# A change to a kernel

A Trainium2 kernel in raw Bass. Each change is traced through the code before it is run; then its result is given, and at the end why.

## The inputs

From the reference program:

~~~python
D_MODEL = 1024
BATCH = 1
SEQ = 256
DEPTH = 2
HEAD_DIM = 64
ROPE_THETA = 10000.0
EPS = 1e-6
Q_BLOCK = 128
A_HEADS = 4
MOBA_BLOCK = 256
MOBA_TOPK = 3
B_HEADS = 8
B_KV_HEADS = 2
WINDOW = 128
C_HEADS = 4
C_HALF = HEAD_DIM // 2
N_BRANCH = 3
D_FF = 2816
CONV_W = 3
A_W = A_HEADS * HEAD_DIM
B_QW = B_HEADS * HEAD_DIM
B_KVW = B_KV_HEADS * HEAD_DIM
C_W = C_HEADS * HEAD_DIM
IN_SIZES = (A_W, A_W, A_W, B_QW, B_KVW, B_KVW, C_W, C_W, C_W, N_BRANCH * D_MODEL)
IN_COLS = sum(IN_SIZES)
SPLIT_POINTS = tuple(np.cumsum(IN_SIZES)[:-1].tolist())
DEPTH_2 = 4
N_MIXERS = 3
RET_HEADS = 4
RET_DK = D_MODEL // RET_HEADS
RET_DV = 2 * RET_DK
RET_CHUNK = 128
GN_EPS = 1e-5
LRU_WIDTH = (5 * D_MODEL) // 4
LRU_BLOCKS = 10
LRU_BLOCK_DIM = LRU_WIDTH // LRU_BLOCKS
CONV_WIDTH = 4
LRU_C = 8.0
MLA_HEADS = 8
MLA_NOPE = 128
MLA_ROPE = 64
MLA_V = 128
MLA_Q_RANK = 384
MLA_KV_RANK = 256
ATTN_BLOCK = 128
D_FF_2 = 4 * D_MODEL
ROPE_BASE = 10000.0
LN_EPS = 1e-5
RMS_EPS = 1e-6
def setup_inputs(seed=0):
    out = dict(first_inputs(seed))
    for name, value in second_inputs(seed + 1).items():
        if name != "x":
            out[name + "_2"] = value
    return out
def setup_inputs(seed=0):
    import zlib
    import numpy as np
    out = dict(_drawn_inputs(seed))
    spreads = {}
    factors = {'qn_a': 8.0,
     'kn_a': 8.0,
     'qn_b': 8.0,
     'kn_b': 8.0,
     'sinks': 7.847,
     'qn_c': 4.759,
     'kn_c': 4.295,
     'subln': 4.365,
     'mlp_norm': 3.463,
     'conv_b': 5.791,
     'ret_gn_g_2': 8.0,
     'lru_conv_b_2': 8.0,
     'lru_b_a_2': 8.0,
     'lru_b_x_2': 8.0,
     'mla_q_norm_2': 8.0,
     'mla_kv_norm_2': 8.0,
     'mla_w_uq_2': 3.663}
    for name, (base, spread) in spreads.items():
        noise = np.random.default_rng([zlib.crc32(name.encode()), seed]).standard_normal(out[name].shape)
        drawn = base * np.exp(spread * noise) if base else spread * noise
        out[name] = __import__('jax').numpy.asarray(drawn.astype(out[name].dtype))
    for name, factor in factors.items():
        out[name] = (out[name] * factor).astype(out[name].dtype)
    return out
~~~

## The kernel

This version passes the check below. Parts that the changes do not touch are left out, as marked.

~~~python
from contextlib import ExitStack, contextmanager
import numpy as np
import concourse.bass as bass
from concourse import mybir
ALU = mybir.AluOpType
ACT = mybir.ActivationFunctionType
F32 = mybir.dt.float32
F32R = mybir.dt.float32r
I32 = mybir.dt.int32
AX = mybir.AxisListType.X
P = 128
S = 256
TT = S // P
D = 1024
DT = D // P
DEPTH = 2
ROWS_DMAS = 5 * DEPTH + 8
HD = 64
# ... lines 19 to 21 left out
A_H, B_H, B_KV, C_H = 4, 8, 2, 4
# ... lines 23 to 33 left out
NSLOT, SLOT = 3, 2048
AHEAD = 2
NBANK = 4
# ... lines 37 to 41 left out
C_SS64 = C_CC64 + TT * HD
C_CC32 = C_SS64 + TT * HD
# ... lines 44 to 54 left out
def shape_constants():
# ... lines 56 to 63 left out
    for dim, cc, ss in ((HD, C_CC64, C_SS64), (32, C_CC32, C_SS32)):
# ... lines 65 to 88 left out
class Count:
    def __init__(self, const):
        self.const, self.per = const, {}
    def at(self, turns, more=0):
        v = self.const + more
        for name, k in self.per.items():
            if k and name in turns:
                v = turns[name] * k + v
        return v
class Use:
    def __init__(self, r, uses, fills, weight, seq):
        self.r, self.uses, self.fills, self.weight, self.seq = r, Count(uses), Count(fills), weight, seq
        self.cols = SLOT
class Ring:
    def __init__(self, n):
        self.n, self.pos, self.uses, self.fills = n, 0, [0] * n, [0] * n
        self.made, self.named = [], {}
    def take(self, *key, weight=1):
        r = self.pos % self.n
        u = self.named[key] = Use(r, self.uses[r], self.fills[r], weight, len(self.made))
        self.made.append(u)
        self.pos += 1
        self.uses[r] += 1
# ... lines 112 to 116 left out
    def loop(self, name, times):
        pos, first, uses, fills = self.pos, len(self.made), list(self.uses), list(self.fills)
        yield
        du = [b - a for a, b in zip(uses, self.uses)]
        df = [b - a for a, b in zip(fills, self.fills)]
        for u in self.made[first:]:
            u.uses.per[name], u.fills.per[name] = du[u.r], df[u.r]
        self.uses = [a + times * b for a, b in zip(uses, du)]
        self.fills = [a + times * b for a, b in zip(fills, df)]
        self.pos = pos
def plan():
    slots, banks, tabs, his = Ring(NSLOT), Ring(NBANK), Ring(1), Ring(1)
    def both(name, times):
# ... lines 130 to 132 left out
        stack.enter_context(his.loop(name, times))
        return stack
    def bank(name, ns, hi=False):
        for n in ns:
            banks.take(name, n)
            if hi:
                his.take(name, n)
# ... lines 140 to 143 left out
    with both("L", DEPTH):
        bank("n1", range(4), True)
        for c in range(9):
            slot("w_in", [c])
            bank("qkv", [c])
        def gate(ns):
            for n in ns:
                slot("w_in", [9 + n])
                bank("g", [n])
        gate(range(4))
        bank("qk", range(7))
        gate([4])
        bank("s", range(4))
        gate([5])
        bank("s", range(4, 8))
        bank("pt", range(4))
        bank("y", [0])
        gate([6])
        bank("s", range(8, 12))
        bank("pt", range(4, 8))
        bank("y", [1])
        gate([7])
        bank("s", range(12, 16))
        bank("pt", range(8, 12))
# ... lines 168 to 184 stand in the diff
            his.take("merged", f)
        slot("w_out", range(4))
        bank("n2", range(4), True)
        def step(n):
            slot("up", [(n, 0), (n, 1)])
            bank("up", [(n, 0), (n, 1)])
            if n:
                slot("down", [n])
            his.take("hid", n)
        step(0)
        with both("it", 4):
            step(1)
            step(2)
        step(9)
        step(10)
# ... lines 200 to 204 left out
    def mlp(n):
        def step(s):
# ... lines 207 to 210 left out
            his.take(f"hid{n}", s)
# ... lines 212 to 247 left out
    for g in range(2):
        his.take("lru", g)
# ... lines 250 to 277 left out
    return slots, banks, tabs, his
def build(nc, I, out):
    slots, banks, tabs, his = plan()
    with ExitStack() as ctx:
# ... lines 282 to 303 left out
        bank = [ctx.enter_context(nc.psum_tensor(f"bank{r}", [P, 512], F32)) for r in range(NBANK)]
        acc = ctx.enter_context(nc.psum_tensor("acc", [P, TT, D], F32))
        def area(at, *shape):
            n = int(np.prod(shape))
            a = arena[:, at:at + n]
# ... lines 309 to 324 left out
        mt1 = area(0, 4, 512)
# ... lines 326 to 329 left out
        mrg = area(7936, 4, 512)
        gat = area(11264, 24, S)
        tmab = [area(13312 + i * 1280, TT, 640) for i in range(2)]
        y1 = xn
# ... lines 334 to 358 left out
        def parts(i, at, j, jat, *shape):
            n = int(np.prod(shape))
            return [spl[k][:, c:c + n].rearrange("p (a b) -> p a b", b=shape[-1]) if len(shape) == 2 else
                    spl[k][:, c:c + n].rearrange("p (a b c) -> p a b c", b=shape[1], c=shape[2])
                    for k, c in ((i, at), (j, jat))]
        hT = parts(0, 0, 0, 2048, DT, S)
        yT1 = parts(1, 0, 1, 2048, DT, S)
        mrgs = parts(0, 0, 0, 2048, DT, S)
        hid = parts(1, 0, 1, 1536, 3, 2, S)
        ryT = parts(0, 0, 1, 0, 16, S)
        lyT = parts(0, 0, 1, 0, LT, S)
        mkr = parts(1, 0, 1, 2048, DT, S)
        yT2 = parts(1, 0, 1, 2048, DT, S)
        def f32(a):
            return a.bitcast(F32)
        slot_full = [sem(f"slot_full{r}") for r in range(NSLOT)]
        slot_hi = [sem(f"slot_hi{r}") for r in range(NSLOT)]
        slot_lo = [sem(f"slot_lo{r}") for r in range(NSLOT)]
        slot_free = [sem(f"slot_free{r}") for r in range(NSLOT)]
        bank_full = [sem(f"bank_full{r}") for r in range(NBANK)]
# ... lines 379 to 385 stand in the diff
        V = {n: sem(n) for n in names}
        block = ctx.enter_context(nc.Block())
        def full(eng, u, turns):
            eng.wait_ge(bank_full[u.r], u.uses.at(turns, 1))
        class Splitter:
            def __init__(self, split):
                self.split, self.next, self.body = split, 0, None
            def upto(self, seq, turns, last=None):
                while self.next <= min(seq, len(slots.made) - 1 if last is None else last):
                    u, t = slots.made[self.next], turns
                    if self.body and self.next >= sum(self.body):
                        u, t = slots.made[self.next - self.body[1]], dict(turns, it=turns["it"] + 1)
                    self.split(u, t)
                    self.next += 1
            def ahead(self, u, turns, last=None):
                self.upto(u.seq + AHEAD, turns, last)
# ... lines 402 to 408 left out
        def evacuated(eng, u, turns):
            eng.wait_ge(bank_read[u.r], u.uses.at(turns, 2))
        @block.sync
        def _(sp):
            def load(u, turns, *moves):
                sp.wait_ge(slot_lo[u.r], u.uses.at(turns, 1))
                for dst, src in moves:
                    sp.dma_start(dst, src).then_inc(slot_full[u.r], 16)
            def columns(w, c, n=256, k=8):
                def at(r):
                    return (raw[r][:, 0:k * n].rearrange("p (k n) -> p k n", n=n),
                            w[:, bass.ds(c, n)].rearrange("(k p) n -> p k n", p=P))
                return at
            def rows(w, c):
                def at(r):
                    return (raw[r][:, :].rearrange("p (k n) -> p k n", n=D),
                            w[bass.ds(c, 2 * P), :].rearrange("(k p) n -> p k n", p=P))
                return at
# ... lines 427 to 429 left out
            with sp.Fori(0, DEPTH) as L:
# ... lines 431 to 433 left out
                for c in range(21):
                    put(slots["w_in", c], t, columns(of("w_in"), c * 256))
                put(slots["w_p", 0], t, rows(of("w_pa"), 0))
                put(slots["w_p", 1], t, rows(of("w_pb"), 0))
                put(slots["w_p", 2], t, rows(of("w_pb"), 256))
                put(slots["w_p", 3], t, rows(of("w_pc"), 0))
# ... lines 440 to 454 left out
            def layer_norm(n):
                u = tabs["ln", n]
                sp.wait_ge(V["tab_free"], u.uses.at(t, 1))
# ... lines 458 to 474 left out
            def retention(n):
# ... lines 476 to 479 left out
                sp.wait_ge(V["tab_free"], u.uses.at(t, 1))
# ... lines 481 to 519 left out
            sp.wait_ge(V["x_ready"], 13)
# ... lines 521 to 523 left out
        def _(pe):
# ... lines 525 to 539 left out
            def flush():
                while done:
                    pe.drain().then_inc(done.pop(0), 1)
            def wait(sem, value):
                flush()
                pe.wait_ge(sem, value)
            def arrived(u, turns):
                if u.cols:
                    pe.wait_ge(slot_lo[u.r], u.uses.at(turns, 2))
                else:
                    pe.wait_ge(slot_full[u.r], u.fills.at(turns, u.weight))
# ... lines 551 to 555 left out
            def open_bank(u, turns):
                pe.wait_ge(bank_read[u.r], u.uses.at(turns, 1))
# ... lines 558 to 578 left out
            def transposes(b, turns, src, f, nf=2):
                o, end = open_bank(b, turns)
                for j in range(nf):
                    for tt in range(TT):
                        mm(o[:, j * S + tt * P:j * S + (tt + 1) * P], src[:, tt, (f + j) * P:(f + j + 1) * P], None,
                           inc=end if (j, tt) == (nf - 1, TT - 1) else None, transpose=True)
# ... lines 585 to 594 left out
            def project(name, n, lhs, turns, ready):
                for c in range(n):
                    ready(c)
                    accumulate(slots[name, c], turns, lambda i: lhs[i][:, 2 * c:2 * c + 2, :], c == 0, c == n - 1,
                               V["acc_full"] if c == n - 1 else None)
# ... lines 600 to 604 left out
            def mlp_loop(turns, steps, step_up, down_name, hid0):
# ... lines 606 to 621 left out
                down(5 * steps + 1, turns, hid0 + 5 * steps + 1, V["acc_full"])
                flush()
            def norm_transposes(name, turns, count):
                for k in range(4):
                    if k == 0:
                        wait(V["xn_ready"], count)
                    transposes(banks[name, k], turns, xn, 2 * k)
            def in_sbuf(name, turns, keys=range(4)):
                flush()
                for k in keys:
                    evacuated(pe, banks[name, k], turns)
# ... lines 633 to 665 left out
            with pe.Fori(0, DEPTH) as L:
                t = {"L": L}
                norm_transposes("n1", t, L * 2 + 1)
                in_sbuf("n1", t)
                for c in range(9):
                    token_major(slots["w_in", c], banks["qkv", c], t)
                def gates(ns):
                    for n in ns:
                        two_tiles(slots["w_in", 9 + n], banks["g", n], t)
# ... lines 675 to 687 left out
                def probs(g, js, first):
                    if g < 3:
                        wait(V["probs"], L * 5 + (g + 1))
                    else:
                        wait(V["diff_ready"], L * 2 + (g - 2))
# ... lines 693 to 695 left out
                    in_sbuf("pt", t, js)
# ... lines 697 to 699 left out
                    for tt in range(TT):
                        for j in range(nh):
                            if g == 0:
                                c = V1A + j * HD
                            elif g < 3:
                                c = V1B + (g - 1) * HD
                            else:
                                c = V1C + ((g - 3) * 2 + j) * HD
                            weighted(o[:, (tt * nh + j) * HD:(tt * nh + j + 1) * HD], pt1[:, g % 2, j, :],
                                     lambda k, c=c: v1[:, k, c:c + HD], tt,
                                     end if (tt, j) == (1, nh - 1) else None)
                gates(range(4))
                wait(V["roped_ab"], L + 1)
                wait(V["roped_c"], L + 1)
                for i in range(7):
                    transposes(banks["qk", i], t, qkr, 2 * i, 2 if i < 6 else 1)
                gates([4])
                in_sbuf("qk", t, range(7))
                softmax_scores("s", range(4), t, pairs)
                gates([5])
                softmax_scores("s", range(4, 8), t, pairs)
                probs(0, [0, 1, 2, 3], 0)
                gates([6])
                softmax_scores("s", range(8, 12), t, pairs)
                probs(1, [4, 5, 6, 7], 4)
                gates([7])
                softmax_scores("s", range(12, 16), t, pairs)
# ... lines 727 to 742 stand in the diff
                        o, end = open_bank(banks["m", 4 * b + f], t)
                        for j in range(2):
                            for k in ks:
                                w, c = tall(slots["w_p", k // 2].r), (2 * f + j) * P
                                product(o[:, j * S:(j + 1) * S], lambda i: w[i][:, k % 2, c:c + P],
                                        lambda i: yT1[i][:, k, :], k == ks[0], k == ks[-1],
                                        end if (j, k) == (1, ks[-1]) else None)
                    for c in cs:
                        freed(slots["w_p", c])
                project("w_out", 4, mrgs, t, lambda c: wait(V["merged"], L * 4 + (c + 1)))
                norm_transposes("n2", t, L * 2 + 2)
                in_sbuf("n2", t)
                def up(s, turns):
                    for gv in range(2):
# ... lines 757 to 759 left out
            wait(V["x_ready"], 5)
            for k in range(4):
                transposes(banks["x0", k], t, x, 2 * k)
            in_sbuf("x0", t)
            def layer_norm(n):
                wait(V["x_ready"], 6 + n)
                for k in range(4):
                    transposes(banks["ln", (n, k)], t, x, 2 * k)
                in_sbuf("ln", t, [(n, k) for k in range(4)])
# ... lines 769 to 772 left out
            def retention(n):
# ... lines 774 to 778 left out
                wait(V["rot_out"], (8, 19)[n])
# ... lines 780 to 785 left out
                for c in range(8, 16):
                    evacuated(pe, banks[k + "w", c], t)
                for h in range(RH):
                    in_sbuf(k + "s", t, [h])
# ... lines 790 to 794 left out
                in_sbuf(k + "o", t, range(8))
                for i in range(8):
                    transposes(banks[k + "t", i], t, ro, 2 * i)
                project(k + "wo", 8, ryT, t, lambda c: wait(V["ry_ready"], 8 * n + c + 1))
# ... lines 799 to 807 left out
            for f in range(LT):
                in_sbuf("lw", t, [f // 2])
# ... lines 810 to 816 left out
            project("lwo", 5, lyT, t, lambda c: wait(V["lru_y"], 1 if c < 2 else 2))
# ... lines 818 to 835 left out
            wait(V["cn_ready"], 1)
            for i in range(3):
                transposes(banks["mc", i], t, mcn, 2 * i, 2 if i < 2 else 1)
            in_sbuf("mc", t, range(3))
# ... lines 840 to 877 left out
            wait(V["rot_out"], 11)
            in_sbuf("mq", t, range(4))
            in_sbuf("mkv", t, range(8))
            softmax_scores("ms", range(8), t, mla_pairs)
            for g in range(2):
                wait(V["mla_probs"], g + 1)
                for j in range(4):
                    prob_transposes("mp", banks["mp", 4 * g + j], t, sc2[:, g, j, :])
                in_sbuf("mp", t, range(4 * g, 4 * g + 4))
# ... lines 887 to 892 left out
            in_sbuf("my", t)
            for i in range(4):
                transposes(banks["mt", i], t, y2, 2 * i)
            in_sbuf("mt", t)
# ... lines 897 to 904 left out
        def col(a, n=1):
            return stat[:, a:a + n]
# ... lines 907 to 914 left out
        K_SSQ, K_VAR, K_STD, K_R = 8, 76, 144, 212
        Y_SSQ, Y_VAR, Y_STD, Y_R = 280, 288, 296, 304
# ... lines 917 to 922 left out
        def sm(g, k, tt=None, j=None):
# ... lines 924 to 953 left out
        def chunk_parts(c):
# ... lines 955 to 957 left out
            return [(i * n, n, o, at) for i, (o, at) in enumerate(where)]
        @block.scalar
        def _(act):
# ... lines 961 to 963 left out
            def split(u, turns):
                if u.cols:
                    act.wait_ge(slot_full[u.r], u.fills.at(turns, u.weight))
                    act.wait_ge(slot_free[u.r], u.uses.at(turns, 1))
# ... lines 968 to 979 left out
            for at, n, src in ((G_RET, 32, I["ret_gn_g_2"].rearrange("n (f p) -> (n f) p", p=P)),
# ... lines 981 to 987 left out
                act.dma_start(grow[at:at + n, :], src).then_inc(V["rows_loaded"], 16)
            for at, n, name in ((T_QA, 64, "qn_a"), (T_KA, 64, "kn_a"), (T_QB, 64, "qn_b"), (T_KB, 64, "kn_b"),
# ... lines 990 to 992 left out
                act.dma_start(tok[:, :, at:at + n], I[name].rearrange("(o l) d -> o l d", o=1)
# ... lines 994 to 998 left out
            def rms_norm(name, turns, count, gain, first):
                act.wait_ge(V["x_ready"], count)
# ... lines 1001 to 1005 left out
                for k in range(4):
# ... lines 1007 to 1012 left out
                    i.then_inc(V["hi_out"], 1)
            def exps(maxed, probs, g, turns, count, scale, sc, sink=False):
# ... lines 1015 to 1022 left out
                i.then_inc(V[probs], 1)
            def hi_part(name, k, o, turns):
                u = banks[name, k]
                full(act, u, turns)
                k = k if isinstance(k, int) else k[1]
                A(o[0][:, 2 * k:2 * k + 2, :], bank[u.r][:, :].rearrange("p (a s) -> p a s", s=S), ACT.Copy)\
                    .then_inc(V["hi_out"], 1)
            with act.Fori(0, DEPTH) as L:
# ... lines 1031 to 1033 left out
                rms_norm("n1", t, L * 2 + 1, PF_ATTN, slots["w_in", 0].seq)
                def squares(o, c, n, chunks):
                    for k in chunks:
                        evacuated(act, banks["qkv", k], t)
                    A(o, qk[:, :, c:c + n], ACT.Square).then_inc(V["qk_squared"], 1)
                for c in range(9):
                    weights.ahead(slots["w_in", c], t)
                    if c % 2 == 0:
                        u = banks["qkv", c]
                        full(act, u, t)
                        for c0, n, o, at in chunk_parts(c):
                            copy(o[:, :, at:at + n], bank[u.r][:, :].rearrange("p (t n) -> p t n", t=TT), u)
# ... lines 1046 to 1053 left out
                def gate(n):
                    weights.ahead(slots["w_in", 9 + n], t)
                    u = banks["g", n]
                    full(act, u, t)
                    copy(gat[:, 2 * n:2 * n + 2, :], bank[u.r][:, :].rearrange("p (a s) -> p a s", s=S), u,
                         func=ACT.Sigmoid)
                def turned(js, g):
                    for i, j in enumerate(js):
                        u = banks["pt", j]
                        full(act, u, t)
                        copy(pt1[:, g % 2, i, :], bank[u.r][:, 0:MAP], u)
                for n in range(4):
                    gate(n)
                for i in range(0, 7, 2):
                    u = banks["qk", i]
                    n = 2 if i < 6 else 1
                    full(act, u, t)
# ... lines 1071 to 1091 stand in the diff
                    weights.ahead(slots["w_out", c], t)
                rms_norm("n2", t, L * 2 + 2, PF_MLP, slots["up", (0, 0)].seq)
                last = slots["down", 11].seq
                def step(s, turns, n):
                    for gv in range(2):
                        weights.ahead(slots["up", (s, gv)], turns, last)
                        u = banks["up", (s, gv)]
                        full(act, u, turns)
                        for j in range(2):
                            f = gv * FFT + 2 * s + j
                            i = A(cgv[:, 2 * (s % 2) + j, gv, :], bank[u.r][:, j * S:(j + 1) * S], ACT.Identity,
                                  scale=feature(PF_CW + 4 * FFT + f, turns), bias=feature(PF_CB + f, turns))
                        i.then_inc(V["conv_scaled"], 1)
                        if gv:
                            evacuated(act, banks["up", (s, 0)], turns)
# ... lines 1107 to 1111 left out
                    A(hid[0][:, s % 2, :, :], hq[:, s % 2, :, :], ACT.Copy).then_inc(V["hi_out"], 1)
# ... lines 1113 to 1124 left out
            def turn_x(name, keys):
                for k in keys:
                    hi_part(name, k, hT, t)
# ... lines 1128 to 1132 left out
            def mlp(n):
                w1, w2 = f"w1_{n}", f"w2_{n}"
                def step(s, turns, used, n):
# ... lines 1136 to 1143 left out
                    A(hid[0][:, s % 3, :, :], hq[:, s % 3, :, :], ACT.Copy).then_inc(V["hi_out"], 1)
# ... lines 1145 to 1155 left out
            def retention(n):
# ... lines 1157 to 1173 left out
                for i in range(8):
                    evacuated(act, banks[k + "t", i], t)
                    A(ryT[0][:, 2 * i:2 * i + 2, :], rg[:, 2 * i:2 * i + 2, :], ACT.Copy).then_inc(V["hi_out"], 1)
# ... lines 1177 to 1215 left out
            for g in range(2):
                fs = slice(5 * g, 5 * g + 5)
                act.wait_ge(V["lru_product"], g + 1)
                A(lyT[0][:, fs, :], lr[:, fs, :], ACT.Copy).then_inc(V["hi_out"], 1)
# ... lines 1220 to 1229 left out
            for c in range(3):
                evacuated(act, banks["mw", c], t)
# ... lines 1232 to 1250 left out
            for i in range(4):
                hi_part("mt", i, yT2, t)
# ... lines 1253 to 1261 left out
        def _(dve):
            T, TS, TTO = nc.vector.tensor_copy, nc.vector.tensor_scalar, nc.vector.tensor_tensor
            STT, RED = nc.vector.scalar_tensor_tensor, nc.vector.tensor_reduce
            def d():
                dve.drain()
            def split(u, turns):
                if u.cols:
                    dve.wait_ge(slot_hi[u.r], u.uses.at(turns, 1))
                    TTO(wlo[u.r][:, 0:u.cols], raw[u.r][:, 0:u.cols], f32(whi[u.r][:, 0:u.cols]), ALU.subtract)\
                        .then_inc(slot_lo[u.r], 1)
            weights = Splitter(split)
            def lo_part(name, k, o, turns):
                u = banks[name, k]
                dve.wait_ge(V["hi_out"], his[name, k].uses.at(turns, 1))
                k = k if isinstance(k, int) else k[1]
                TTO(o[1][:, 2 * k:2 * k + 2, :], bank[u.r][:, :].rearrange("p (a s) -> p a s", s=S),
                    f32(o[0][:, 2 * k:2 * k + 2, :]), ALU.subtract).then_inc(bank_read[u.r], 1)
# ... lines 1279 to 1286 left out
            for i in range(4):
                TS(turn[:, i, :], ang[:, i, :], float(1 / (2 * np.pi)), 0.25 if i % 2 == 0 else 0.0, ALU.mult, ALU.add)
            d()
            magic = 1.5 * 2.0 ** 23
            TS(turn, turn, magic, None, ALU.add)
            d()
            TS(turn, turn, -magic, None, ALU.add)
            c1 = 6.28125
            c2 = float(np.floor((2 * np.pi - c1) * 2 ** 20) / 2 ** 20)
            for c in (c1, c2, 2 * np.pi - c1 - c2):
                d()
                STT(out=ang, in0=turn, scalar=-float(c), in1=ang, op0=ALU.mult, op1=ALU.add)
            d()
            for i in (0, 2):
                TS(ang[:, i, :], ang[:, i, :], float(np.pi / 2), None, ALU.add)
# ... lines 1302 to 1304 left out
            dve.sem_inc(V["x_ready"], 1)
# ... lines 1306 to 1317 left out
            def rstd(ssq, var, std, r, n, denom, eps, ready, rooted, count):
                TS(col(var, n), col(ssq, n), 1.0 / denom, eps, ALU.mult, ALU.add).then_inc(V[ready], 1)
# ... lines 1320 to 1322 left out
            def rms_norm(name, turns, count, gain, first):
# ... lines 1324 to 1328 left out
                for k in range(4):
                    u = banks[name, k]
                    dve.wait_ge(V["hi_out"], his[name, k].uses.at(turns, 1))
                    for j in range(2):
                        f = 2 * k + j
                        i = STT(out=hT[1][:, f, :], in0=bank[u.r][:, j * S:(j + 1) * S],
                                scalar=parc[:, gain + f:gain + f + 1], in1=f32(hT[0][:, f, :]), op0=ALU.mult,
                                op1=ALU.subtract)
                    i.then_inc(bank_read[u.r], 1)
            def masked_max(name, ms, turns, sc, g, mask, scale, maxed, sink=None):
                for j, m in enumerate(ms):
                    u = banks[name, m]
                    full(dve, u, turns)
                    TTO(sc[:, g % 2, j, :], bank[u.r][:, 0:MAP], mask, ALU.add).then_inc(bank_read[u.r], 1)
                d()
                RED(sm(g, 0, 0), sc[:, g % 2, :, 0:P], AX, ALU.max)
                RED(sm(g, 0, 1), sc[:, g % 2, :, P:MAP], AX, ALU.max)
# ... lines 1346 to 1348 left out
                else:
# ... lines 1350 to 1356 left out
                    TTO(sm(g, 5, 0), sink, sm(g, 1, 0), ALU.add)
                    TTO(sm(g, 5, 1), sink, sm(g, 1, 1), ALU.add).then_inc(V[maxed], 1)
            def lo_hidden(h, turns, r):
                dve.wait_ge(V["hi_out"], h.uses.at(turns, 1))
                TTO(hid[1][:, r, :, :], hq[:, r, :, :], f32(hid[0][:, r, :, :]), ALU.subtract)\
                    .then_inc(V["hid_ready"], 1)
            dve.wait_ge(V["tok_loaded"], 16 * 12)
            with dve.Fori(0, DEPTH) as L:
# ... lines 1365 to 1370 left out
                TS(col(SUBG + 33), col(SUBG + 32), -1.0, 1.0, ALU.mult, ALU.add)
                d()
                RED(col(LAM, 2), col(PROD, 64).rearrange("p (a n) -> p a n", a=2), AX, ALU.add)\
# ... lines 1374 to 1376 left out
                TTO(col(NLAM), col(LAM_E + 1), col(LAM_E), ALU.subtract)
                d()
                TTO(col(NLAM), col(NLAM), col(SUBG + 32), ALU.subtract)
                rms_norm("n1", t, L * 2 + 1, PF_ATTN, slots["w_in", 0].seq)
                for c in range(9):
                    weights.ahead(slots["w_in", c], t)
                    if c % 2:
                        u = banks["qkv", c]
                        full(dve, u, t)
                        for c0, n, o, at in chunk_parts(c):
                            i = T(o[:, :, at:at + n],
                                  bank[u.r][:, :].rearrange("p (t n) -> p t n", t=TT)[:, :, c0:c0 + n])
                        i.then_inc(bank_read[u.r], 1)
                def gates_ahead(*ns):
                    for n in ns:
                        weights.ahead(slots["w_in", 9 + n], t)
                ks = col(K_SSQ, 68).rearrange("p (t h) -> p t h", t=TT)
                kv = col(K_VAR, 68).rearrange("p (t h) -> p t h", t=TT)
                dve.wait_ge(V["qk_squared"], L * 3 + 3)
                for h, nh, n, sq in ((0, 8, HD, tmab[0][:, :, 0:512]), (8, 10, HD, tmab[1]), (18, 16, 32, tmc[0])):
                    for tt in range(TT):
                        RED(ks[:, tt, h:h + nh], sq[:, tt, :].rearrange("p (h n) -> p h n", n=n), AX, ALU.add)
                d()
                TS(kv[:, :, 0:18], ks[:, :, 0:18], 1.0 / HD, EPS, ALU.mult, ALU.add)
                TS(kv[:, :, 18:34], ks[:, :, 18:34], 1.0 / 32, EPS, ALU.mult, ALU.add).then_inc(V["qk_var"], 1)
# ... lines 1402 to 1404 left out
                gates_ahead(0)
                normed_rope(TTO, d, QA1, 0, 8, HD, ((T_QA, 4), (T_KA, 4)), C_CC64, C_SS64, tmab)
                TTO(qkr[:, :, 0:512], tmab[0][:, :, 0:512], tmab[1][:, :, 0:512], ALU.add)
                d()
                gates_ahead(1)
                normed_rope(TTO, d, QB1, 8, 10, HD, ((T_QB, 8), (T_KB, 2)), C_CC64, C_SS64, tmab)
                for g in range(2):
                    o = qkr[:, :, 512:1024].rearrange("p t (j g n) -> p t j g n", g=2, n=HD)[:, :, :, g, :]
                    a, b = (tm[:, :, g * 256:(g + 1) * 256].rearrange("p t (j n) -> p t j n", n=HD) for tm in tmab)
                    TTO(o, a, b, ALU.add)
                TTO(qkr[:, :, 1024:1152], tmab[0][:, :, 512:640], tmab[1][:, :, 512:640], ALU.add)\
                    .then_inc(V["roped_ab"], 1)
                gates_ahead(2, 3)
# ... lines 1418 to 1422 left out
                def scores(g):
                    sink = tokc[:, T_SINK + 4 * (g - 1):T_SINK + 4 * g] if g in (1, 2) else None
                    masked_max("s", range(4 * g, 4 * g + 4), t, sc1, g, band if g in (1, 2) else causal,
                               (HD if g < 3 else 32) ** -0.5, "scores_max", sink)
                def values(g, js):
                    dve.wait_ge(V["probs"], L * 5 + (g + 1))
                    if g in (1, 2):
                        TTO(sm(g, 2), sm(g, 2), sm(g, 3), ALU.add)
# ... lines 1431 to 1433 left out
                    if g >= 3:
# ... lines 1435 to 1440 left out
                        for tt in range(TT):
                            c0, c1 = tt * P, (2 * tt + 1) * P
                            for j in range(2):
                                p0, p1 = sc1[:, g % 2, 2 * j, c0:c1], sc1[:, g % 2, 2 * j + 1, c0:c1]
                                last = STT(out=p0, in0=p1, scalar=sm(g, 5, tt, 2 * j), in1=p0, op0=ALU.mult,
                                           op1=ALU.add)
                        last.then_inc(V["diff_ready"], 1)
# ... lines 1448 to 1450 left out
                    for tt in range(TT):
                        r = sm(g, 4, tt)
                        if g >= 3:
                            r = r.rearrange("p (h c) -> p h c", c=2)[:, :, 0]
                        last = TTO(y1[:, tt, c:c + nh * HD].rearrange("p (h n) -> p h n", n=HD),
                                   bank[u.r][:, tt * nh * HD:(tt + 1) * nh * HD].rearrange("p (h n) -> p h n", n=HD),
                                   spread(r, nh, HD), ALU.mult)
                    last.then_inc(bank_read[u.r], 1)
                gates_ahead(4)
                scores(0)
                gates_ahead(5)
                scores(1)
                values(0, (0, 1, 2, 3))
                gates_ahead(6)
                scores(2)
                values(1, (4, 5, 6, 7))
                gates_ahead(7)
                scores(3)
# ... lines 1469 to 1484 stand in the diff
                    TTO(yc[tt], yc[tt], spread(col(Y_R + 4 * tt, 4), 4, HD), ALU.mult)
                d()
                for tt in range(TT):
# ... lines 1488 to 1516 stand in the diff
                    dve.wait_ge(V["acc_full"], count)
                    TTO(x[:, 0, :], x[:, 0, :], acc[:, 0, :], ALU.add)
                    TTO(x[:, 1, :], x[:, 1, :], acc[:, 1, :], ALU.add).then_inc(V["x_ready"], 1)
                residual(L * 2 + 1)
                rms_norm("n2", t, L * 2 + 2, PF_MLP, slots["up", (0, 0)].seq)
                last = slots["down", 11].seq
                def step(s, turns, n):
                    for gv in range(2):
                        weights.ahead(slots["up", (s, gv)], turns, last)
                        u = banks["up", (s, gv)]
                        dve.wait_ge(V["conv_scaled"], n * 2 + (gv + 1))
                        for sh in (1, 2):
                            for j in range(2):
                                y = cgv[:, 2 * (s % 2) + j, gv, sh:S]
                                f = gv * FFT + 2 * s + j
                                i = STT(out=y, in0=bank[u.r][:, j * S:(j + 1) * S - sh],
                                        scalar=feature(PF_CW + (2 - sh) * 2 * FFT + f, turns), in1=y,
                                        op0=ALU.mult, op1=ALU.add)
# ... lines 1535 to 1539 left out
                    lo_hidden(his["hid", s], turns, s % 2)
# ... lines 1541 to 1553 left out
            def turn_x(name, keys):
                for k in keys:
                    lo_part(name, k, hT, t)
            def layer_norm(n, last=False):
                dve.wait_ge(V["acc_full"], 5 + n)
                for tt in range(TT):
                    STT(out=xn[:, tt, :], in0=x[:, tt, :], scalar=ALPHA, in1=acc[:, tt, :], op0=ALU.mult, op1=ALU.add)
# ... lines 1561 to 1568 left out
                TS(col(LVAR, 2), col(MV, 4).rearrange("p (t c) -> p t c", c=2)[:, :, 1], LN_EPS, None, ALU.add)\
# ... lines 1570 to 1573 left out
                for tt in (1, 0):
                    i = TS(xn[:, tt, :], xn[:, tt, :], col(MV + 2 * tt), col(LR + tt), ALU.subtract, ALU.mult)
# ... lines 1576 to 1578 left out
                dve.wait_ge(V["tab_full"], tabs["ln", n].fills.at(t, 32))
                TTO(xn[:, 0, :], xn[:, 0, :], tab[:, 0:D], ALU.mult)
                d()
                TTO(x[:, 0, :], xn[:, 0, :], tab[:, D:2 * D], ALU.add)
                dve.wait_ge(V["ln_gained"], n + 1)
                dve.drain().then_inc(V["x_ready"], 1)
                dve.drain().then_inc(V["tab_free"], 1)
                if not last:
                    turn_x("ln", [(n, k) for k in range(4)])
            def mlp(n):
                w1, w2 = f"w1_{n}", f"w2_{n}"
                def step(s, turns):
                    weights.ahead(slots[w1, s], turns)
                    evacuated(dve, banks[w1, s], turns)
# ... lines 1593 to 1596 left out
                    lo_hidden(his[f"hid{n}", s], turns, s % 3)
# ... lines 1598 to 1607 left out
            def softplus():
# ... lines 1609 to 1612 left out
                TS(col(SPZ2, LT), col(SPE, LT), 2.0, None, ALU.add)
# ... lines 1614 to 1620 left out
                TS(col(SPQ, LT), col(SPZ2, LT), 1 / 17, 1 / 15, ALU.mult, ALU.add)
                for n in (13, 11, 9, 7, 5, 3, 1):
# ... lines 1623 to 1625 left out
                    TS(col(SPQ, LT), col(SPQ, LT), 1 / n, None, ALU.add)
# ... lines 1627 to 1633 left out
                TTO(col(SP, LT), col(SPQ, LT), col(SPE, LT), ALU.add)
# ... lines 1635 to 1644 left out
            def retention(n):
# ... lines 1646 to 1653 left out
                dve.wait_ge(V["tab_full"], tabs[k + "decay", 0].fills.at(t, 16))
# ... lines 1655 to 1659 left out
                dve.drain().then_inc(V["tab_free"], 1)
                for h in range(RH):
# ... lines 1662 to 1670 left out
                    TS(col(LVAR, 2), col(MV, 4).rearrange("p (t c) -> p t c", c=2)[:, :, 1], LN_EPS, None, ALU.add)\
# ... lines 1672 to 1675 left out
                    for tt, u in enumerate(us):
                        TS(ro[:, tt, h * RDV:(h + 1) * RDV], bank[u.r][:, :], col(MV + 2 * tt), col(LR + tt),
                           ALU.subtract, ALU.mult).then_inc(bank_read[u.r], 1)
                    weights.ahead(slots[k + "w", 17 + 2 * h], t)
                weights.ahead(slots[k + "wo", 0], t)
                def lo(i):
                    dve.wait_ge(V["hi_out"], his[k + "t", i].uses.at(t, 1))
                    TTO(ryT[1][:, 2 * i:2 * i + 2, :], rg[:, 2 * i:2 * i + 2, :], f32(ryT[0][:, 2 * i:2 * i + 2, :]),
                        ALU.subtract).then_inc(V["ry_ready"], 1)
                for c in range(16, 24):
                    evacuated(dve, banks[k + "w", c], t)
# ... lines 1687 to 1705 left out
            for c in range(5):
# ... lines 1707 to 1709 left out
                for sh in (1, 2, 3):
                    for j in range(2):
                        f = 2 * c + j
                        tap = G_LCW + 10 * (3 - sh) + f
                        last = STT(out=lu[:, f, sh:S], in0=bank[u.r][:, j * S:(j + 1) * S - sh],
                                   scalar=parg[:, tap:tap + 1], in1=lu[:, f, sh:S], op0=ALU.mult, op1=ALU.add)
# ... lines 1716 to 1720 left out
            for g in range(2):
                fs = slice(5 * g, 5 * g + 5)
                evacuated(dve, banks["lg", 5 * g + 4], t)
                for f in range(5 * g, 5 * g + 4):
                    evacuated(dve, banks["lg", f], t)
# ... lines 1726 to 1728 left out
            for g in range(2):
# ... lines 1730 to 1732 left out
                TS(lr[:, fs, :], lth[:, fs, :], 1.0, None, ALU.add)
# ... lines 1734 to 1738 left out
            for g in range(2):
# ... lines 1740 to 1743 left out
                for f in range(5 * g, 5 * g + 5):
                    nc.vector.tensor_tensor_scan(lr[:, f, :], la[:, f, :], li[:, f, :], 0.0, ALU.mult, ALU.add)
            d()
            evacuated(dve, banks["lw", 5], t)
            for c in range(6, 10):
                evacuated(dve, banks["lw", c], t)
# ... lines 1750 to 1753 left out
            for g in range(2):
                fs = slice(5 * g, 5 * g + 5)
                dve.wait_ge(V["hi_out"], his["lru", g].uses.at(t, 1))
                TTO(lyT[1][:, fs, :], lr[:, fs, :], f32(lyT[0][:, fs, :]), ALU.subtract).then_inc(V["lru_y"], 1)
# ... lines 1758 to 1764 left out
            TS(col(C_VAR, 2), col(C_SSQ, 2), 1.0 / QR, EPS, ALU.mult, ALU.add)
            TS(col(C_VAR + 2, 2), col(C_SSQ + 2, 2), 1.0 / KVR, EPS, ALU.mult, ALU.add).then_inc(V["ckv_var"], 1)
# ... lines 1767 to 1803 left out
            for i in range(4):
                lo_part("mt", i, yT2, t)
            project("mwo", 4)
            layer_norm(4)
            mlp(2)
            layer_norm(5)
            retention(1)
            layer_norm(6)
            mlp(3)
            layer_norm(7, True)
        @block.gpsimd
        def _(pool):
            TTO, T = nc.gpsimd.tensor_tensor, nc.gpsimd.tensor_copy
            with pool.Fori(0, DEPTH) as L:
                t = {"L": L}
# ... lines 1819 to 1829 stand in the diff
                    pool.wait_ge(V["silu_done"], n + 1)
                    TTO(hq[:, s % 2, :, :], sgl[:, 2 * (s % 2):2 * (s % 2) + 2, :],
                        cgv[:, 2 * (s % 2):2 * (s % 2) + 2, 1, :], ALU.mult).then_inc(V["product_ready"], 1)
                gated(0, t, L * 11, L * 10 + 1)
                with pool.Fori(0, 4) as it:
                    for s in (1, 2):
                        gated(s, {"L": L, "it": it}, L * 11 + it * 2 + s, L * 10 + it * 2 + s)
                for s in (9, 10):
                    gated(s, t, L * 11 + s, L * 10 + s)
            def layer_norm(n):
                pool.wait_ge(V["ln_scaled"], n + 1)
                pool.wait_ge(V["tab_full"], tabs["ln", n].fills.at({}, 32))
                TTO(xn[:, 1, :], xn[:, 1, :], tab[:, 0:D], ALU.mult)
                pool.drain()
                TTO(x[:, 1, :], xn[:, 1, :], tab[:, D:2 * D], ALU.add).then_inc(V["ln_gained"], 1)
            def rotate(u, n, tm, out1, out2):
                evacuated(pool, u, {})
                c, s = tm[:, 2 * (n % 2), :], tm[:, 2 * (n % 2) + 1, :]
                TTO(out1, c[:, 0:S], s[:, S:2 * S], ALU.subtract)
                TTO(out2, c[:, S:2 * S], s[:, 0:S], ALU.add).then_inc(V["rot_out"], 1)
# ... lines 1850 to 1859 left out
            pool.wait_ge(slot_lo[u.r], u.uses.at({}, 2))
# ... lines 1861 to 1867 left out
            for k in range(3):
                u = slots["muq", k]
                pool.wait_ge(slot_full[u.r], u.fills.at({}, 16))
# ... lines 1871 to 1883 left out
_INS = """x attn_norm w_in qn_a kn_a qn_b kn_b sinks qn_c kn_c lam_q1 lam_k1 lam_q2 lam_k2 subln w_pa w_pb w_pc
# ... lines 1885 to 1899 left out
~~~

## The check

Each version is built for the chip and then run in the instruction-level simulator with its race detector on. The run must end, and the outputs must be finite and agree with the reference within bounds. A version can fail by a data race, a semaphore race, a deadlock, NaN or inf, wrong values, a read of memory that it has not written, or a refusal by the build. The simulator fills memory that was never written with NaN and refuses most reads of bytes that still belong to an earlier tile.

## Change 1, to the kernel above

~~~diff
--- before.py
+++ after.py
@@ -168,17 +168,19 @@
         bank("y", [2])
         gate([8])
         bank("s", range(16, 20))
+        gate([9])
         bank("pt", [12, 13])
         bank("y", [3])
-        gate([9, 10])
+        gate([10])
+        bank("yt", range(3), True)
         bank("pt", [14, 15])
         bank("y", [4])
         gate([11])
-        bank("yt", range(4), True)
         slot("w_p", [0])
         bank("m", range(4))
         slot("w_p", [1, 2])
         bank("m", range(4, 8))
+        bank("yt", [3], True)
         slot("w_p", [3])
         bank("m", range(8, 12))
         for f in range(4):
@@ -379,7 +381,7 @@
         bank_read = [sem(f"bank_read{r}") for r in range(NBANK)]
         names = ("loaded pos_loaded x_loaded rows_loaded tok_loaded zeroed angles_ready softplus_in softplus_exp lam_in lam_exp "
                  "x_squared var_ready std_ready xn_ready qk_squared qk_var qk_std qk_scaled roped_ab roped_c "
-                 "scores_max probs diff_ready yc_var yc_std yc_ready merge_added merged acc_full x_ready "
+                 "scores_max probs diff_ready yc_var yc_std yc_ready branches_added merge_added merged acc_full x_ready "
                  "conv_scaled silu_done hid_ready hid_used relu_done rot_out gn_var gn_std "
                  "ry_ready lru_nl lru_exp lru_ratio lru_root lru_product lru_y kpe_copied ckv_squared ckv_var ckv_std cn_ready rope_w "
                  "mla_max mla_probs tab_full tab_free hi_out product_ready ln_var ln_std ln_scaled ln_gained trig_ready stored").split()
@@ -727,16 +729,19 @@
                 probs(2, [8, 9, 10, 11], 8)
                 gates([8])
                 softmax_scores("s", range(16, 20), t, pairs)
+                gates([9])
                 probs(3, [12, 13], 12)
-                gates([9, 10])
+                gates([10])
+                in_sbuf("y", t, range(3))
+                for i in range(3):
+                    transposes(banks["yt", i], t, y1, 2 * i)
                 probs(4, [14, 15], 14)
                 gates([11])
-                in_sbuf("y", t, range(3))
-                wait(V["yc_ready"], L + 1)
-                for i in range(4):
-                    transposes(banks["yt", i], t, y1, 2 * i)
-                in_sbuf("yt", t)
                 for b, (ks, cs) in enumerate((((0, 1), (0,)), ((2, 3, 4, 5), (1, 2)), ((6, 7), (3,)))):
+                    if b == 2:
+                        wait(V["yc_ready"], L + 1)
+                        transposes(banks["yt", 3], t, y1, 6)
+                    in_sbuf("yt", t, [k // 2 for k in ks[::2]])
                     for c in cs:
                         arrived(slots["w_p", c], t)
                     for f in range(4):
@@ -1071,21 +1076,25 @@
                     copy(qkT[:, 2 * i:2 * i + n, :], bank[u.r][:, 0:n * S].rearrange("p (a s) -> p a s", s=S), u)
                 gate(4)
                 for g, (js, gs) in enumerate((((0, 1, 2, 3), (5,)), ((4, 5, 6, 7), (6,)), ((8, 9, 10, 11), (7,)),
-                                              ((12, 13), (8,)), ((14, 15), (9, 10)))):
+                                              ((12, 13), (8, 9)), ((14, 15), (10,)))):
                     exps("scores_max", "probs", g, t, L * 5 + (g + 1), (HD if g < 3 else 32) ** -0.5, sc1,
                          g in (1, 2))
                     for n in gs:
                         gate(n)
+                    if g == 4:
+                        for i in range(3):
+                            hi_part("yt", i, yT1, t)
                     turned(js, g)
-                gate(11)
+                weights.ahead(slots["w_in", 20], t)
                 act.wait_ge(V["yc_var"], L + 1)
                 A(col(Y_STD, 8), col(Y_VAR, 8), ACT.Sqrt).then_inc(V["yc_std"], 1)
-                for i in range(4):
-                    hi_part("yt", i, yT1, t)
-                for c in range(4):
+                gate(11)
+                for c in range(3):
                     weights.ahead(slots["w_p", c], t)
+                hi_part("yt", 3, yT1, t)
+                weights.ahead(slots["w_p", 3], t)
                 for f in range(4):
-                    act.wait_ge(V["merge_added"], L * 8 + (5 + f))
+                    act.wait_ge(V["merge_added"], L * 4 + (1 + f))
                     A(mrgs[0][:, 2 * f:2 * f + 2, :], mrg[:, f, :].rearrange("p (a s) -> p a s", s=S), ACT.Copy)\
                         .then_inc(V["hi_out"], 1)
                 for c in range(4):
@@ -1469,16 +1478,19 @@
                 values(2, (8, 9, 10, 11))
                 gates_ahead(8)
                 scores(4)
+                gates_ahead(9)
                 values(3, (12, 13))
-                gates_ahead(9, 10)
+                gates_ahead(10)
+                for i in range(3):
+                    lo_part("yt", i, yT1, t)
                 values(4, (14, 15))
                 gates_ahead(11)
                 d()
                 yc = [y1[:, tt, 768:1024].rearrange("p (h n) -> p h n", n=HD) for tt in range(TT)]
                 for tt in range(TT):
-                    TTO(mrg[:, 0, tt * C_H * HD:(tt + 1) * C_H * HD], y1[:, tt, 768:1024], y1[:, tt, 768:1024], ALU.mult)
-                d()
-                RED(col(Y_SSQ, 8), mrg[:, 0, :].rearrange("p (h n) -> p h n", n=HD), AX, ALU.add)
+                    TTO(mt1[:, 3, tt * C_H * HD:(tt + 1) * C_H * HD], y1[:, tt, 768:1024], y1[:, tt, 768:1024], ALU.mult)
+                d()
+                RED(col(Y_SSQ, 8), mt1[:, 3, :].rearrange("p (h n) -> p h n", n=HD), AX, ALU.add)
                 d()
                 rstd(Y_SSQ, Y_VAR, Y_STD, Y_R, 8, HD, EPS, "yc_var", "yc_std", L + 1)
                 for tt in range(TT):
@@ -1488,29 +1500,32 @@
                     last = TTO(yc[tt], yc[tt], tokc[:, T_SUB:T_SUB + 64].rearrange("p (o n) -> p o n", o=1)
                                .to_broadcast([P, 4, HD]), ALU.mult)
                 last.then_inc(V["yc_ready"], 1)
-                for i in range(4):
-                    lo_part("yt", i, yT1, t)
                 weights.ahead(slots["w_p", 0], t)
-                for n in (11,):
-                    evacuated(dve, banks["g", n], t)
+                evacuated(dve, banks["g", 11], t)
+                def lo_merged(f):
+                    dve.wait_ge(V["hi_out"], his["merged", f].uses.at(t, 1))
+                    TTO(mrgs[1][:, 2 * f:2 * f + 2, :], mrg[:, f, :].rearrange("p (a s) -> p a s", s=S),
+                        f32(mrgs[0][:, 2 * f:2 * f + 2, :]), ALU.subtract).then_inc(V["merged"], 1)
                 for b in range(3):
-                    if b == 1:
-                        weights.ahead(slots["w_p", 1], t)
+                    if b:
+                        weights.ahead(slots["w_p", b], t)
                     if b == 2:
-                        weights.ahead(slots["w_p", 2], t)
+                        lo_part("yt", 3, yT1, t)
+                        weights.ahead(slots["w_p", 3], t)
                     for f in range(4):
                         u = banks["m", 4 * b + f]
                         full(dve, u, t)
                         if b == 2:
-                            dve.wait_ge(V["merge_added"], L * 8 + (1 + f))
+                            dve.wait_ge(V["branches_added"], L * 4 + (1 + f))
                         TTO((mt1 if b else mrg)[:, f, :], bank[u.r][:, :],
                             gat[:, 8 * b + 2 * f:8 * b + 2 * f + 2, :].rearrange("p a s -> p (a s)"),
                             ALU.mult).then_inc(bank_read[u.r], 1)
-                weights.ahead(slots["w_p", 3], t)
-                for f in range(4):
-                    dve.wait_ge(V["hi_out"], his["merged", f].uses.at(t, 1))
-                    TTO(mrgs[1][:, 2 * f:2 * f + 2, :], mrg[:, f, :].rearrange("p (a s) -> p a s", s=S),
-                        f32(mrgs[0][:, 2 * f:2 * f + 2, :]), ALU.subtract).then_inc(V["merged"], 1)
+                        if b == 2:
+                            d()
+                            TTO(mrg[:, f, :], mrg[:, f, :], mt1[:, f, :], ALU.add).then_inc(V["merge_added"], 1)
+                            if f:
+                                lo_merged(f - 1)
+                lo_merged(3)
                 for c in range(4):
                     weights.ahead(slots["w_out", c], t)
                 def residual(count):
@@ -1819,11 +1834,9 @@
                 pool.wait_ge(V["qk_scaled"], L + 1)
                 normed_rope(TTO, lambda: pool.drain(), QC1, 18, 16, 32, ((T_QC, 8), (T_KC, 8)), C_CC32, C_SS32, tmc)
                 TTO(qkr[:, :, 1152:1664], tmc[0], tmc[1], ALU.add).then_inc(V["roped_c"], 1)
-                for b in (1, 2):
-                    for f in range(4):
-                        evacuated(pool, banks["m", 4 * b + f], t)
-                        TTO(mrg[:, f, :], mrg[:, f, :], mt1[:, f, :], ALU.add).then_inc(V["merge_added"], 1)
-                    pool.drain()
+                for f in range(4):
+                    evacuated(pool, banks["m", 4 + f], t)
+                    TTO(mrg[:, f, :], mrg[:, f, :], mt1[:, f, :], ALU.add).then_inc(V["branches_added"], 1)
                 def gated(s, turns, n, used):
                     pool.wait_ge(V["hid_used"], used)
                     evacuated(pool, banks["up", (s, 1)], turns)
~~~

### Trace

1. Hunks in order.
- `plan`: `gate([9])` moves before `pt` 12–13. `yt` 0–2 moves before `pt` 14–15 and `yt` 3 between `m` 4–7 and `m` 8–11. The ring `his` follows.
- Names: `branches_added` is added.
- PE: the same moves; `wait(V["yc_ready"])` now covers only `yt` 3; `in_sbuf("yt", ...)` is split per branch.
- ACT: gates 9 and 10 shift, `hi_part` is split 3 + 1, gate 11 follows the sqrt, and `merge_added` counts 4 per layer.
- DVE: `lo_part` is split, the square scratch becomes `mt1[:, 3]`, the third branch is added on DVE, and `lo_merged` is interleaved.
- Pool: only branch 1 is added, incrementing `branches_added`.

2. Bank positions within the layer, from `n1` = 0: `g8` 59, `s16..19` 60–63, `g9` 64, `pt12` 65, `pt13` 66, `y3` 67, `g10` 68, `yt0..2` 69–71, `pt14` 72, `pt15` 73, `y4` 74, `g11` 75, `m0..3` 76–79, `m4..7` 80–83, `yt3` 84, `m8..11` 85–88. Modulo 4 (up to a constant shift), `g9` is 0, `yt0..2` are 1, 2, 3, `g11` is 3, `yt3` is 0 and `m8` is 1. PE issues `gates([9])`, `probs(3, ...)`, `gates([10])`, three transposes, `probs(4, ...)`, `gates([11])`, m, m, `yt3`, m: the plan's order. The number of takes is unchanged, so `n2` still starts at 89.

3. Does ACT increment `hi_out` in `his` order? The plan has yt0, yt1, yt2, yt3, merged 0–3. ACT runs `hi_part` 0–2 at `g == 4`, then 3, then the merged loop. The orders agree, so each DVE count names the right copy.

4. Can the gate 9 move stall? PE opens `g9` after `s16` is read. `scores(4)` reads it after `gates_ahead(8)`, which splits up to w_in 19 in the slot of w_in 16 (gate 7). If PE postpones a release to `flush`, that one goes out at `probs(2, ...)`'s `wait`. `gates_ahead(9)` splits up to w_in 20, in gate 8's slot; in that case the `wait` opening `probs(3, ...)` flushes it after gate 9 is issued. Gate 9 needs only w_in 18, split earlier, and `s16` read, and DVE reaches `scores(4)` before `gates_ahead(9)`. ACT's `gate(9)` comes after `exps` 3 and needs the same release. No cycle.

5. Around `yt` 0–2: PE needs `pt12` and `pt13` copied (ACT, g = 3) and `y3` read, which `values(3, ...)` does before `gates_ahead(10)`. That call splits up to w_p 0 in gate 9's slot, flushed at `probs(3, ...)`. ACT supplies its high part in `gate(10)`, after `exps` 4, whose `scores_max` came from `scores(4)`. Then `hi_part`, `lo_part`, `values(4, ...)`. `pt15` reuses yt0's bank and `y4` yt1's; both `lo_part` increments precede `values(4, ...)`, and its `diff_ready` is what `probs(4, ...)` waits for. ACT's `turned` follows its three copies, as PE's order requires.

6. Are y1 columns 0–767 final at the early transposes? yt0–2 read columns 0–255, 256–511 and 512–767: twelve heads of 64 from groups 0–2. `in_sbuf("y", t, range(3))` waits for those three reads with their attached increments. The normalisation writes `y1[:, tt, 768:1024]`, which is disjoint. The exact column assignment in `values` is left out. yt3 reads from column 768 after `wait(V["yc_ready"], L + 1)`.

7. Is yT1 free earlier? It is `parts(1, 0, 1, 2048, DT, S)`; among the printed views, `hid` of the previous layer shares it and its matmuls precede this layer's start. Some buffer definitions are left out, including those of pt1 and v1; no printed line places them in `spl`.

8. ACT after the loop: `weights.ahead(slots["w_in", 20], t)` splits up to w_p 1, in gate 10's slot, flushed by `in_sbuf("y", ...)`. It precedes the `yc_var` wait, so DVE's `gates_ahead(11)` gets its high part before producing `yc_var`. Had it followed the sqrt, the two would block each other; its place closes that. DVE needs gate 11 only at `evacuated(dve, banks["g", 11], t)`, after `yc_ready`.
DVE's preceding `weights.ahead(slots["w_p", 0], t)` needs w_p 2, in gate 11's slot. PE flushes that at the first `in_sbuf("yt", ...)`, and ACT splits it after `gate(11)`, whose bank (yt2's) is already read.

9. Weights across branches. `ahead` of w_p 1 needs w_p 0 freed: PE finishes m0–3 and flushes in branch 1's `in_sbuf`. `ahead` of w_p 2 needs w_p 1 freed for w_out 0: PE's branch 1 needs m0–3 read (DVE branch 0) and w_p 1–2, both split. Its releases are flushed by `wait(V["yc_ready"], L + 1)`, ahead of the yt3 transposes. Thus ACT can pass its third `ahead` and reach `hi_part("yt", 3, ...)`, and DVE can reach its `lo_part`. `ahead` of w_p 3 needs w_p 2, released by the same flush. yt3 uses m4's bank, read in DVE branch 1; m11 needs yt3 read, which precedes the f loop.

10. `in_sbuf` lists: `ks[::2]` gives (0,), (2, 4), (6,), so k // 2 gives [0], [1, 2], [3]. These cover k = 0–1, 2–5 and 6–7 of yT1.

11. Scratch: is `mt1[:, 3]`, arena 1536–2047, still live elsewhere? The write follows `values(4, ...)`, which consumed the last attention bank. PE has then finished the score, probability and value products, and `roped_c` precedes the score products. Every attention reader is done. The RED is followed by `d()`, and branch 1's write at f = 3 comes later on DVE.

12. Merge: Pool waits for m4+f read; that DVE increment follows the `mrg[:, f, :]` write of branch 0. Pool adds and increments `branches_added` to L*4+1..4. DVE at b = 2 waits L*4+(1+f) before overwriting mt1, so both Pool's read of mt1 and its mrg write are over. Then `d()` orders the mt1 write before the add. The Trainium skill's VectorE page says the automatic pipeline flush does not make a same-engine read-after-write safe, so this explicit drain matters. The sum order is unchanged.

13. `merge_added` now rises 4 per layer; ACT waits L*4+1 to L*4+4, on layer 1 values 5–8. DVE waits for f−1's copy only after incrementing for f, and `lo_merged(3)` comes last, so ACT is never starved. `merged` totals 4 per layer, and PE waits L*4+(c+1). mrgs overlays hT; its first write follows m8, issued after gate 11's hT reads.

14. Pool's removed `drain` separated two passes over the same mrg; one pass over disjoint f remains. Operands of the DVE add are SBUF float32 at the same partition start. ACT and DVE readers of one yt bank are ordered by `hi_out`, so the bank-sharing rule on the PSUM page holds.

15. Weighing: no printed line yields a cycle, a lost order or a wrong count. The riskiest new access is DVE's `mrg += mt1` with Pool having written mrg; `dve.wait_ge(V["branches_added"], L * 4 + (1 + f))` and the following `d()` close it. The remaining doubt is in omitted buffer placements. The forecast is a pass.

Verdict before the run: it passes the check (chance of passing: 86 in 100).

### Result

The version passed the check.

## Why change 1 passed

A near version deadlocked:

~~~text
DeadlockException: Deadlock detected!
simulate(): machine quiescent with 33 timeline(s) still parked — deadlock:
  core 0 I-10742: parked on SemWait { wait: SyncWait { sync_type: semaphore, id: 144, ant_name: Some("yc_var"), wait_mode: sem_ge_reg, wait_value: None, wait_reg: Some("Activation_tmp_10377") }, receive_overhead_ns: 8 }
  core 0 I-12721: parked on SemWait { wait: SyncWait { sync_type: semaphore, id: 104, ant_name: Some("slot_hi1"), wait_mode: sem_ge_reg, wait_value: None, wait_reg: Some("DVE_tmp_12686") }, receive_overhead_ns: 7 }
[cut]
~~~

From that version to this one:

~~~diff
--- before.py
+++ after.py
@@ -1086,4 +1086,5 @@
                             hi_part("yt", i, yT1, t)
                     turned(js, g)
+                weights.ahead(slots["w_in", 20], t)
                 act.wait_ge(V["yc_var"], L + 1)
                 A(col(Y_STD, 8), col(Y_VAR, 8), ACT.Sqrt).then_inc(V["yc_std"], 1)
~~~

ACT could most easily break at its `yc_var` wait. On DVE, `gates_ahead(11)` stands before `rstd(Y_SSQ, ...)`, which increments `yc_var`. That call is `weights.ahead(slots["w_in", 20], t)`, and with `AHEAD = 2` it splits through w_p 1. DVE's `split` first waits on `slot_hi`, which the high part on ACT must raise.

`gate(10)` on ACT reaches only w_in 19 plus 2, that is w_p 0. The added `weights.ahead(slots["w_in", 20], t)` splits w_p 1 before ACT waits. It can proceed: w_p 1 takes gate 10's slot, and PE releases that slot without needing `yc_var`.

The near version lacks only this line. There w_p 1 would first be split inside `gate(11)`, after the `yc_var` wait. The message shows ACT on `yc_var` and DVE on `slot_hi1`. w_p 1 is the layer's slot take 22, and 22 modulo 3 is 1, so `slot_hi1` is likely its semaphore, if the layer starts at slot 0. The two waits form the cycle. The deciding rule comes from the code: each engine's program order plus these waits.

The trace in hindsight. The forecast was right. Step 8 decided it: it put the split of w_p 1 before the `yc_var` wait and foresaw that "Had it followed the sqrt, the two would block each other". The near run, with no split before the wait, bears that out. Recounted: `g9` at 64, `yt0..2` at 69–71, `n2` at 89, the slot reuse three takes apart, the `in_sbuf` lists and the `merge_added` values all hold. Steps 6 and 7 rested partly on left-out lines (column assignment in `values`, placement of `pt1` and `v1`), and step 4 on a left-out release. For the checked run the pass settles these doubts; it settles nothing about the chip.

To carry over. When an engine's wait is moved ahead of work that also splits prefetched weights, count how far the other engine's prefetch reaches before it signals that wait, and check that the waiting engine has already done its own part of that same slot.
